# A change to a kernel

A Trainium2 kernel in raw Bass. Each change is traced through the code before it is run; then its result is given, and at the end why.

## The inputs

From the reference program:

~~~python
D_MODEL = 1024
BATCH = 1
SEQ = 512
DEPTH = 2
D_FF = 4 * D_MODEL
NORM_EPS = 1e-6
N_EVEN = (DEPTH + 1) // 2
N_ODD = DEPTH // 2
GDN_HEADS = 8
GDN_HEAD_DIM = 64
GDN_WIDTH = GDN_HEADS * GDN_HEAD_DIM
GDN_CONV = 4
GDN_CHUNK = 64
SC_WIDTH = D_MODEL - GDN_WIDTH
SC_CONV = 3
EVEN_IN = 4 * GDN_WIDTH + 2 * GDN_HEADS + 3 * SC_WIDTH
NSA_HEADS = 16
NSA_HEAD_DIM = D_MODEL // NSA_HEADS
NSA_KV_GROUPS = 4
NSA_HPG = NSA_HEADS // NSA_KV_GROUPS
NSA_KV_WIDTH = NSA_KV_GROUPS * NSA_HEAD_DIM
CMP_BLOCK = 32
CMP_STRIDE = 16
CMP_HIDDEN = 256
SEL_BLOCK = 64
N_SELECT = 16
WINDOW = 512
Q_BLOCK = 128
ODD_IN = NSA_HEADS * NSA_HEAD_DIM + 6 * NSA_KV_WIDTH + 3 * NSA_HEADS
ROPE_THETA = 500000.0
ROPE_DIM = NSA_HEAD_DIM // 4
N_HEADS = D_MODEL // 128
QK_NOPE_DIM = 64
QK_ROPE_DIM = 32
QK_HEAD_DIM = QK_NOPE_DIM + QK_ROPE_DIM
V_HEAD_DIM = 64
ATTN_WIDTH = N_HEADS * V_HEAD_DIM
Q_LORA_RANK = D_MODEL // 4
KV_LORA_RANK = D_MODEL // 4
ROPE_THETA_2 = 10000.0
N_BRANCHES = 2
def setup_inputs(seed=0):
    out = dict(first_inputs(seed))
    for name, value in second_inputs(seed + 1).items():
        if name != "x":
            out[name + "_2"] = value
    return out
def setup_inputs(seed=0):
    import zlib
    import numpy as np
    out = dict(_drawn_inputs(seed))
    spreads = {}
    factors = {'mix_norm': 4.146,
     'mlp_norm': 5.125,
     'final_norm': 5.281,
     'ev_o_norm': 8.0,
     'od_cmp_pos': 3.553,
     'norm_g_2': 4.035,
     'q_latent_g_2': 8.0,
     'kv_latent_g_2': 8.0,
     'w_uq_2': 3.502,
     'q_head_g_2': 8.0,
     'k_head_g_2': 8.0,
     'b_merge_2': 7.545}
    for name, (base, spread) in spreads.items():
        noise = np.random.default_rng([zlib.crc32(name.encode()), seed]).standard_normal(out[name].shape)
        drawn = base * np.exp(spread * noise) if base else spread * noise
        out[name] = jnp.asarray(drawn.astype(out[name].dtype))
    for name, factor in factors.items():
        out[name] = (out[name] * factor).astype(out[name].dtype)
    return out
~~~

## The kernel

This version passes the check below. Parts that the changes do not touch are left out, as marked.

~~~python
import numpy as np
from concourse import mybir
F32 = mybir.dt.float32
F32R = mybir.dt.float32r
BF16 = mybir.dt.bfloat16
ACT = mybir.ActivationFunctionType
ALU = mybir.AluOpType
AX = mybir.AxisListType.X
P = 128
T = 512
D = 1024
KT = D // P
NT = T // P
FF_PARTS = 4
RING = 3
TILES = 8
GEMM_BANKS = 4
EPS = 1e-6
GDN_H, GDN_D = 8, 64
NSA_H, NSA_D, NSA_G = 16, 64, 4
N_CMP = T // 16
KC_ROW = (T + 16) // 2
MLA_H, MLA_QK, MLA_NOPE, MLA_ROPE = 8, 96, 64, 32
FG = 4
ROPE_SWAP = np.roll(np.arange(MLA_ROPE), MLA_ROPE // 2)
LAYERS2 = 2
NEG = -1e30
NSA_HEADS = [4 * (2 * (j // 4) + s) + j % 4 for j in range(8) for s in range(2)]
def columns(widths):
    at, out = 0, {}
    for name, width in widths:
        out[name] = (at, width)
        at += width
    return out, at
COMMON, COMMON_N = columns([("ident", P), ("ones", P)])
# ... lines 36 to 38 left out
PHASE_N = max(PHASE0_N, PHASE1_N, PHASE2_N)
PARAMS, PARAMS_N = columns([
# ... lines 41 to 85 left out
def stream_of(inp):
    blocks = []
    def pad(w, cols):
        return np.pad(w, ((0, 0), (0, cols - w.shape[1])))
    def add(tiles):
        tiles = list(tiles)
        assert len(tiles) % TILES == 0
        for n in range(0, len(tiles), TILES):
            blocks.append(np.concatenate(tiles[n:n + TILES], 1))
    def out_major(w):
        return [w[k:k + P, m:m + P] for m in range(0, w.shape[1], P) for k in range(0, w.shape[0], P)]
    def in_major(w):
        return [w[k:k + P, m:m + P] for k in range(0, w.shape[0], P) for m in range(0, w.shape[1], P)]
    def mlp(layer):
        up, down = inp["w_up"][layer], inp["w_down"][layer]
        for q in range(FF_PARTS):
            add(out_major(up[:, q * D:(q + 1) * D]))
            add(out_major(down[q * D:(q + 1) * D]))
# ... lines 104 to 108 left out
    for m in range(4):
        for first in (2064 + 512, 2064 + 1024, 2064):
            add(out_major(w[:, first + m * P:first + (m + 1) * P]))
    w = inp["ev_w_out"][0]
    add(out_major(w[512:]))
# ... lines 114 to 125 left out
    ang = 2 * np.pi * (np.arange(T)[:, None] * np.arange(T)[None, :] % T) / T
    dft_t = [np.cos(ang).astype(np.float32), np.sin(ang).astype(np.float32)]
    for l in range(LAYERS2):
        w = inp["w_in_2"][l]
        cq, ckv, kpe, za, uf, zf, ga, gf = np.split(w, np.cumsum([256, 256, 32, 512, 512, 512, 1024]), axis=1)
        kpe = np.concatenate([np.zeros((D, MLA_NOPE), w.dtype), kpe, kpe[:, ROPE_SWAP]], 1)
        for part in (cq, ckv, kpe, uf):
            add(out_major(part))
        uq = inp["w_uq_2"][l].reshape(256, MLA_H, MLA_QK)
        add(out_major(np.concatenate([uq, uq[:, :, MLA_NOPE + ROPE_SWAP]], 2).reshape(256, MLA_H * P)))
        ukv = inp["w_ukv_2"][l].reshape(256, MLA_H, 2, 64)
        add(out_major(ukv[:, :, 0].reshape(256, 512)))
        add(in_major(ukv[:, :, 1].reshape(256, 512)))
        add(out_major(za))
        add(out_major(zf))
        add(b for k in range(NT) for part in dft_t for b in in_major(part[k * P:(k + 1) * P]))
        pa, pf = out_major(inp["w_attn_proj_2"][l]), out_major(inp["w_fourier_proj_2"][l])
        for m in range(KT):
            add(out_major(ga[:, m * P:(m + 1) * P]))
            add(out_major(gf[:, m * P:(m + 1) * P]))
            add(pa[4 * m:4 * m + 4] + pf[4 * m:4 * m + 4])
        add(out_major(inp["w_out_2"][l]))
    return np.ascontiguousarray(np.stack(blocks))
def parameter_array(inp):
    out = np.zeros((P, PARAMS_N), np.float32)
    def put(name, a, n=0):
        at = PARAMS[name][0] + n
        out[:a.shape[0], at:at + a.shape[1]] = a
    def tiles(v):
        return v.reshape(-1, P).T
    out[:, PARAMS["eps"][0]] = EPS
    for l in range(2):
        put("mix_norm", tiles(inp["mix_norm"][l]), l * KT)
        put("mlp_norm", tiles(inp["mlp_norm"][l]), l * KT)
    put("final_norm", tiles(inp["final_norm"]))
    put("conv", inp["ev_qkv_conv"][0].reshape(4, 12, P).transpose(2, 1, 0).reshape(P, 48))
    put("sc_conv", inp["ev_sc_conv"][0].reshape(3, 4, P).transpose(2, 1, 0).reshape(P, 12))
    put("o_norm", np.tile(inp["ev_o_norm"][0], 2)[:, None])
    put("a_log", inp["ev_a_log"][0][:, None])
    put("dt_bias", inp["ev_dt_bias"][0][:, None])
    put("cmp_pos", inp["od_cmp_pos"][0].reshape(16, P).T)
    for k in range(2):
        put("cmp_k_w2", np.tile(inp["od_cmp_k_w2"][0][k * P:(k + 1) * P], (1, 2)), k * P)
        put("cmp_v_w2", inp["od_cmp_v_w2"][0][k * P:(k + 1) * P], k * NSA_D)
    for l in range(LAYERS2):
        put("norm2", tiles(inp["norm_g_2"][l]), l * KT)
        put("q_latent", tiles(inp["q_latent_g_2"][l]), l * 2)
        put("kv_latent", tiles(inp["kv_latent_g_2"][l]), l * 2)
        for name in ("q_head", "k_head"):
            gain = inp[name + "_g_2"][l]
            put(name, np.concatenate([gain, gain[MLA_NOPE + ROPE_SWAP]])[:, None], l)
        for branch in range(2):
            put("merge", tiles(inp["b_merge_2"][l, branch]), (l * 2 + branch) * KT)
    return out
L2_ORDER = [4, 5, 6, 7, 0, 1, 2, 3]
BESIDE = {2: [("gT",)], 3: [("gc",)], 4: [("gl",)], 5: [("gcr",)], **{6 + p: [("bb", p)] for p in range(4)}, 10: []}
for n, i in enumerate(L2_ORDER):
    BESIDE[3 + n] = BESIDE[3 + n] + [("l2", i)]
BESIDE_V = [[("pcT", n) for n in range(NT) if k == (0, 1, 3, 5)[n]] + [("rope", k)] for k in range(KT)]
ROPE_KEYS = {0: (8, 9), 2: (10, 11)}
SCAN_OUT = [(0,), (1, 2), (3, 4), (5,), (6, 7)]
DECAYED = ("gcb", "qk", "kk")
NORMS = [0, 1, 2, 3, "final", 4, 5]
def plan_core():
    block, bank, split = {}, {}, {}
    uses, fills, turn, at = [0] * 8, [0] * 8, [0, 0], 0
    def use(key, pool):
        b = pool * GEMM_BANKS + turn[pool] % 4
        turn[pool] += 1
        take(key, b, key[0] in DECAYED + ("kt", "vt") or pool == 1 and key[0] not in ("l2", "on", "lat", "hs2"))
    def take(key, b, announced=True):
        bank[key] = (b, uses[b], fills[b])
        uses[b] += 1
        fills[b] += announced
    def gemm(keys, blocks):
        nonlocal at
        for key in keys:
            block[key] = (at, at + blocks - 1)
            use(key, 0)
        at += blocks
    def scratch(*key):
        use(key, 1)
    def splits(*keys):
        for key in keys:
            split[key] = len(split)
    def norm(n):
        scratch("ssq", n)
        if n != "final":
            splits(*[("h", n, k) for k in range(KT)])
    def each(name, *rest, n):
        for m in range(n):
            gemm([(name, *rest, m)], 1)
    def mlp(layer):
        norm(2 * layer + 1)
        for q in range(FF_PARTS):
            each("up", layer, q, n=KT)
            splits(*[("a", layer, q, m) for m in range(KT)])
            each("down", layer, q, n=KT)
    norm(0)
    gemm([("ab",)], 1)
    each("qkv", n=12)
    each("z", n=4)
    for i in range(4):
        for name in ("cg", "hs", "bg"):
            gemm([(name, i)], 1)
        splits(("yb", i))
    for t in range(12):
        for key in BESIDE.get(t, ()):
            scratch(*key)
    for name in DECAYED:
        for s in range(2):
            use((name, s), 0)
    for p in range(4):
        for level in range(7):
            for name in (("y", "dx") if level else ("xt",)):
                for s in range(2):
                    scratch(name, 2 * p + s, level)
            if p == 0 and 1 <= level <= NT:
                use(("kt", level - 1), 0)
                use(("vt", level - 1), 0)
            if p < 3 and 1 <= level <= 2:
# ... lines 247 to 261 left out
    for m in range(0, KT, 2):
        gemm([("outb", m), ("outb", m + 1)], 1)
    for p in range(4):
        scratch("on", p)
    splits(*[("ya", p) for p in range(4)])
    for m in range(0, KT, 2):
        gemm([("out", 0, m), ("out", 0, m + 1)], 1)
# ... lines 269 to 340 left out
def halves(a, level, odd):
    return a.rearrange("p (g two e) -> p two g e", two=2, e=2 ** level)[:, odd]
def grouped(a, level):
    return a.rearrange("p (g e) -> p g e", e=2 ** level)
class Core:
    pass
def place(nc, c):
    at = (nc.sbuf_base + 63) // 64 * 64
    top = nc.sbuf_usable_end
    def put(name, shape, offset, dtype=F32):
        size = (4 * int(np.prod(shape[1:])) + 31) // 32 * 32
        assert offset + size <= top, (name, offset + size - top)
        return nc.alloc_sbuf_tensor_at(name, shape, dtype, offset=offset), offset + size
# ... lines 354 to 394 left out
    c.tok, o = put("tok", [P, 8, 32], o)
    c.S, o = put("S", [P, 4, GDN_D], o)
    MT_0, o = put("MT_0", [P, 2, T], o)
    c.notyet16, o = put("notyet16", [P, P], o, BF16)
# ... lines 399 to 457 left out
def add_semaphores(nc, ctx, c):
    def sem(name):
        return ctx.enter_context(nc.semaphore(name))
# ... lines 461 to 472 left out
    c.block_used = sem("block_used")
    c.split_src = sem("split_src")
    c.split_hi = sem("split_hi")
    c.split_lo = sem("split_lo")
# ... lines 477 to 523 left out
def program_tensor(pe, nc, c, block, bank, split):
# ... lines 525 to 527 left out
    def claim(key):
        b, n, _ = bank[key]
        if n:
            pe.wait_ge(c.bank_read[b], n)
        return c.psum[b]
    def fill(key):
        return c.bank_filled[bank[key][0]]
    def read(key):
        b, n, _ = bank[key]
        pe.wait_ge(c.bank_read[b], n + 1)
    def three(out, w_hi, w_lo, x_hi, x_lo, first, last):
        mm(out, w_hi, x_lo, start=first, stop=False)
        mm(out, w_lo, x_hi, start=False, stop=False)
        return mm(out, w_hi, x_hi, start=False, stop=last)
    def gemm(key, x_hi, x_lo, tile0=0, needs=None, cols=T, view=None):
        out = claim(key)[:, 0:cols]
        if view:
            out = view(out)
        for k in range(len(x_hi)):
            b, t = block[key][0] + (tile0 + k) // TILES, (tile0 + k) % TILES
            if k == 0 or t == 0:
                pe.wait_ge(c.w_lo_ready, b + 1)
            if needs:
                needs(k)
            w = slice(t * P, t * P + P)
            ins = three(out, c.w_hi[:, b % RING, w], c.w_lo[:, b % RING, w], x_hi[k], x_lo[k],
                        k == 0, k == len(x_hi) - 1)
            if t == TILES - 1:
                ins.then_inc(c.block_used, 1)
    def token_major(keys, x_hi, x_lo, n_in, needs=None, beside=None):
        outs = [claim(key) for key in keys]
        first, last = block[keys[0]]
        for k in range(n_in):
            b, half = first + k // 2, k % 2
            if half == 0:
                pe.wait_ge(c.w_lo_ready, b + 1)
# ... lines 564 to 574 left out
    def sum_squares(key, over, n=1, rows=P):
        out = claim(key)
        for k in range(n):
            i = sums[0]
            pe.wait_ge(c.sq_ready, i + 1)
            mm(out[0:rows, :], over, c.sq[0:rows, i % 2, :], start=k == 0, stop=k == n - 1).then_inc(c.sq_used, 1)
            sums[0] += 1
    def norm_sum(n):
        i = NORMS.index(n)
        out = claim(("ssq", n))
        pe.wait_ge(c.norm_sum, (i + 1) * (KT - 1))
        mm(out[:, :], ones, c.norm[:, i % 2, :], start=True, stop=True).then_inc(fill(("ssq", n)), 1)
    def tiles(t, n=KT, first=0):
        return [t[:, first + k, :] for k in range(n)]
    def parted(*key, first=0):
        return lambda k: pe.wait_ge(c.split_lo, split[(*key, first + k)] + 1)
    h_hi, h_lo = tiles(c.h_hi), tiles(c.h_lo)
    a_hi, a_lo = tiles(c.a_hi), tiles(c.a_lo)
    def mlp(layer):
        n = 2 * layer + 1
        for q in range(FF_PARTS):
            for m in range(KT):
                gemm(("up", layer, q, m), h_hi, h_lo, needs=parted("h", n) if q == m == 0 else None)
                if q == m == 0:
                    norm_sum(n)
            for m in range(KT):
                gemm(("down", layer, q, m), a_hi, a_lo, needs=parted("a", layer, q) if m == 0 else None)
# ... lines 602 to 658 left out
    for p in range(4):
# ... lines 660 to 666 left out
        for level in range(1, 6):
# ... lines 668 to 675 left out
            if p == 0 and level <= NT:
                ch = level - 1
                for name, first in (("kt", 4), ("vt", 8)):
                    out = claim((name, ch))
                    for n in range(4):
                        ins = nc.tensor.transpose(out[:, n * P:n * P + P], c.qkv[:, first + n, ch * P:ch * P + P], ident)
                    ins.then_inc(fill((name, ch)), 1)
            if p < 3:
# ... lines 684 to 705 left out
        for s in range(2):
            out = claim(("dx", 2 * p + s, 6))
            read(("y", 2 * p + s, 6))
            for ch in range(NT):
                ins = mm(out[low, ch * 64:ch * 64 + 64], c.Y[high, s, ch * 64:ch * 64 + 64], c.XT[high, s, ch * P + 64:ch * P + P],
                         start=True, stop=True)
            ins.then_inc(fill(("dx", 2 * p + s, 6)), 1)
        for s in range(2):
            h = 2 * p + s
            out = claim(("u", h))
            read(("dx", h, 6))
            if p == s == 0:
                read(("kt", NT - 1))
                read(("vt", NT - 1))
            for ch, t in enumerate(chunks):
                ins = mm(out[:, ch * 64:ch * 64 + 64], c.XT[:, s, t], c.vb[:, ch, h * 64:h * 64 + 64], start=True, stop=True)
            ins.then_inc(fill(("u", h)), 1)
            out = claim(("w", h))
            for ch, t in enumerate(chunks):
                ins = mm(out[64 * s:64 * s + 64, t], c.kbe[:, ch, h * 64:h * 64 + 64], c.XT[:, s, t], start=True, stop=True)
            ins.then_inc(fill(("w", h)), 1)
    for p in range(4):
        out = claim(("eg", p))
        mm(out[:, :], k0["pair_row"][0:8, p * P:p * P + P], c.gc_row[0:8, :], start=True, stop=True)\
            .then_inc(fill(("eg", p)), 1)
    def short_half(tiles_out):
        for m in tiles_out:
            gemm(("outb", m), a_hi[4:8], a_lo[4:8], tile0=4 * (m % 2), needs=parted("yb") if m == 0 else None)
    for h in range(GDN_H):
        read(("w", h))
    pe.wait_ge(c.qe_ready, 4)
    for ch, t in enumerate(chunks):
        if ch:
            read(("ds", ch - 1))
            for s in range(2):
                out, r = claim(("ws", ch, s)), slice(64 * s, 64 * s + 64)
                for p in range(4):
                    ins = mm(out[:, p * 64:p * 64 + 64], c.wT[r, p, t], c.S[r, p, :], start=True, stop=True)
                ins.then_inc(fill(("ws", ch, s)), 1)
        out = claim(("o", ch))
        if ch:
            read(("ws", ch, 1))
        else:
            pe.wait_ge(c.vnew_ready, 1)
        for h in range(GDN_H):
            r, p = slice(64 * (h % 2), 64 * (h % 2) + 64), h // 2
            o = out[r, p * P:p * P + P]
            if ch:
                mm(o, c.S[r, p, :], c.qkv[r, p, t], start=True, stop=False)
            ins = mm(o, c.vnew[:, h * 64:h * 64 + 64], (c.AT0, c.AT1)[h // 4][:, h % 4, t], start=ch == 0, stop=True)
        ins.then_inc(fill(("o", ch)), 1)
        out = claim(("ds", ch))
        for h in range(GDN_H):
            r, p = slice(64 * (h % 2), 64 * (h % 2) + 64), h // 2
            ins = mm(out[r, p * 64:p * 64 + 64], c.kd[:, ch, h * 64:h * 64 + 64], c.vnew[:, h * 64:h * 64 + 64],
                     start=True, stop=True)
        ins.then_inc(fill(("ds", ch)), 1)
        short_half(SCAN_OUT[ch])
    for p in range(4):
        sum_squares(("on", p), k0["blk64"])
    short_half(SCAN_OUT[NT])
    for m in range(KT):
        gemm(("out", 0, m), a_hi[0:4], a_lo[0:4], tile0=4 * (m % 2), needs=parted("ya") if m == 0 else None)
    mlp(0)
    gemm(("gl_gates",), h_hi, h_lo, needs=parted("h", 2))
    norm_sum(2)
    for name, n in (("kc", 2), ("vc", 2), ("q", 8)):
        for i in range(n):
            gemm((name, i), h_hi, h_lo)
    for kv in range(2):
        parted("kc", kv)(1)
        for m in range(2):
            rows = [[t[:, kv, :, pp:pp + 8 * (N_CMP - 1) + 1:8] for pp in range(16)] for t in (c.kc_hi, c.kc_lo)]
            gemm(("cmp1", kv, m), rows[0], rows[1], cols=5 * N_CMP,
                 view=lambda o: o.rearrange("p (g c) -> p g c", g=5))
    out = claim(("rcol",))
    pe.wait_ge(c.norm_ready, NORMS.index(2) + 1)
    for tt in range(NT):
        ins = mm(out[:, tt:tt + 1], c.norm[0:1, NORMS.index(2) % 2, tt * P:tt * P + P], ones[0:1, 0:1], start=True, stop=True)
    ins.then_inc(fill(("rcol",)), 1)
    out = claim(("gateT",))
    pe.wait_ge(c.gate_ready, 1)
    for tt in range(NT):
        ins = nc.tensor.transpose(out[:, 48 * tt:48 * tt + 48], c.gate_row[0:48, tt * P:tt * P + P], ident[0:48, 0:48])
    ins.then_inc(fill(("gateT",)), 1)
    gemm(("ks", 0), h_hi, h_lo)
    pa = {n: c.params[:, a:a + w] for n, (a, w) in PARAMS.items()}
    out = claim(("kcb",))
    read(("cmp1", 0, 0))
    read(("cmp1", 0, 1))
    for k in range(2):
        ins = mm(out[:, 0:P], pa["cmp_k_w2"][:, k * P:k * P + P], c.hid_k[:, k, :], start=k == 0, stop=k == 1)
    ins.then_inc(fill(("kcb",)), 1)
    gemm(("ks", 1), h_hi, h_lo)
    out = claim(("vcb",))
    read(("cmp1", 1, 0))
    read(("cmp1", 1, 1))
    for g in range(NSA_G):
        for k in range(2):
            ins = mm(out[:, g * 64:g * 64 + 64], c.hid_v[:, k, g * P:g * P + P], pa["cmp_v_w2"][:, k * 64:k * 64 + 64],
                     start=k == 0, stop=k == 1)
    ins.then_inc(fill(("vcb",)), 1)
    def block_scores(qt):
        out = claim(("sc", qt))
        for j in range(8):
            ins = mm(out[:, j * 64:j * 64 + 64], c.q[:, j, qt * P:qt * P + P], c.kcb[:, j // 4, :, :].rearrange("p s c -> p (s c)"),
                     start=True, stop=True)
        ins.then_inc(fill(("sc", qt)), 1)
    k1 = {n: c.phase1[:, a:a + w] for n, (a, w) in PHASE1.items()}
    pe.wait_ge(c.phase1_loaded, 16)
    def partners(i):
        out, src = claim(("rope", i)), c.q[:, i, :] if i < 8 else (c.ks, c.kw)[(i - 8) // 2][:, i % 2, :]
        if i >= 8:
            read((("ks", "kw")[(i - 8) // 2], i % 2))
        mm(out[:, :], k1["rot"], src, start=True, stop=True).then_inc(fill(("rope", i)), 1)
    read(("kcb",))
    read(("q", 7))
    for qt in range(NT):
        block_scores(qt)
        for i in ROPE_KEYS.get(qt, ()):
            partners(i)
        if qt < 2:
            gemm(("kw", qt), h_hi, h_lo)
    def beside_values(k):
        for name, i in BESIDE_V[k]:
            if name == "rope":
                partners(i)
                continue
            out = claim(("pcT", i))
            pe.wait_ge(c.cmp_p, i + 1)
            for n in range(4):
                ins = nc.tensor.transpose(out[:, n * P:n * P + P], c.cmp_e[:, i, n * P:n * P + P], ident)
            ins.then_inc(fill(("pcT", i)), 1)
# ... lines 839 to 884 left out
    for l in range(LAYERS2):
# ... lines 886 to 898 left out
        for i in range(4):
            gemm(("kn", l, i), cn_hi[2:4], cn_lo[2:4], tile0=2 * i, needs=parted("cn", l, first=2) if i == 0 else None)
        for batch in range(4):
            for h in range(4):
# ... lines 903 to 949 left out
        outs = [claim(("f", l, g)) for g in range(FG)]
        first = block[("f", l, 0)][0]
        for g in range(FG):
            for tt in range(NT):
                read(("dd", l, g, tt))
        for tt in range(NT):
            pe.wait_ge(c.w_lo_ready, first + tt + 1)
            for part in range(2):
                w, d = slice(part * T, part * T + T), slice(part * P, part * P + P)
                for g in range(FG):
                    slot = (first + tt) % RING
                    ins = three(outs[g][:, :], c.d_hi[:, tt, g, d], c.d_lo[:, tt, g, d], c.w_hi[:, slot, w], c.w_lo[:, slot, w],
                                tt == part == 0, tt == NT - 1 and part == 1)
# ... lines 963 to 971 left out
def x_final(eng, c, bank, n, k):
    if n == 0:
        eng.wait_ge(c.x_loaded[k // 2], 16)
        return
    if n == 4:
        eng.wait_ge(c.final_ready, k + 1)
        return
    key = {1: ("out", 0, k), 2: ("down", 0, FF_PARTS - 1, k), 3: ("out", 1, k), "final": ("down", 1, FF_PARTS - 1, k),
           5: ("out2", 0, k)}[n]
    b, use, _ = bank[key]
    eng.wait_ge(c.bank_read[b], use + 1)
def source_numbers(split):
    return {key: n for n, key in enumerate(k for k in split if k[0] in ("h", "ya", "cn", "m"))}
def program_scalar(act, nc, c, block, bank, split, n_blocks):
    f = nc.scalar.activation
    source = source_numbers(split)
    pa = {n: c.params[:, a:a + w] for n, (a, w) in PARAMS.items()}
    eps = pa["eps"]
    count = {"w": 0, "sq": 0, "used": 0, "rstd": 0, "step": 0, "norm_sq": 0}
    reader = [None, None]
    def weights(upto):
        while count["w"] <= min(upto, n_blocks - 1):
            b = count["w"]
            act.wait_ge(c.raw_loaded[b % RING], 16 * (b // RING + 1))
            if b >= RING:
                act.wait_ge(c.block_used, b - RING + 1)
            f(c.w_hi[:, b % RING, :], c.raw[:, b % RING, :], ACT.Copy).then_inc(c.w_hi_ready, 1)
            count["w"] += 1
    def product(key):
        weights(block[key][1] + 2)
        act.wait_ge(c.block_used, block[key][1] + 1)
        return c.psum[bank[key][0]]
    def filled(key):
        b, _, n = bank[key]
        act.wait_ge(c.bank_filled[b], n + 1)
        return c.psum[b]
    def read(key):
        b, n, _ = bank[key]
        act.wait_ge(c.bank_read[b], n + 1)
    def release(key):
        return c.bank_read[bank[key][0]]
    def step(ins):
        ins.then_inc(c.scalar_step, 1)
        count["step"] += 1
        act.wait_ge(c.scalar_step, count["step"])
    def square_buffer(i, sem, value):
        if reader[i % 2]:
            act.wait_ge(*reader[i % 2])
        reader[i % 2] = (sem, value)
        return c.sq[:, i % 2, :]
    def square(src, rows=P):
        i = count["sq"]
        f(square_buffer(i, c.sq_used, i + 1)[0:rows, :], src, ACT.Square).then_inc(c.sq_ready, 1)
        count["sq"] += 1
    def log_mean(dst, key, width, n=1, rows=P):
        count["used"] += n
        act.wait_ge(c.sq_used, count["used"])
        f(dst, c.psum[bank[key][0]][0:rows, :], ACT.Ln, bias=eps[0:rows, :], scale=1.0 / width).then_inc(release(key), 1)
    def rstds(keys, width, n=1):
        outs = [c.rstd[:, (count["rstd"] + i) % 2, :] for i in range(len(keys))]
        for key, out in zip(keys, outs):
            log_mean(out, key, width, n)
        for key, out in zip(keys, outs):
            read(key)
            f(out, out, ACT.Exp, scale=-0.5).then_inc(c.rstd_ready, 1)
        count["rstd"] += len(keys)
    def hi(key, dst, after=None):
        if after:
            read(after)
        elif key in source:
            act.wait_ge(c.split_src, source[key] + 1)
        f(dst, c.stage[:, split[key] % 3, :], ACT.Copy).then_inc(c.split_hi, 1)
    def norm_tile(n, k, split_too=True):
# ... lines 1045 to 1056 left out
    def norm_root(n):
        out = c.norm[:, NORMS.index(n) % 2, :]
        f(out, filled(("ssq", n))[:, :], ACT.Ln, bias=eps, scale=1.0 / D).then_inc(release(("ssq", n)), 1)
        read(("ssq", n))
        f(out, out, ACT.Exp, scale=-0.5).then_inc(c.norm_ready, 1)
    def products_before_norm(n, *key):
        for m in range(KT):
            passed(*key, m)
            if m:
                norm_tile(n, m - 1)
        norm_tile(n, KT - 1)
    def passed(*key):
        weights(block[key][1] + 2)
    def mlp(layer):
        weights(block[("up", layer, 0, 0)][1] + 2)
        norm_root(2 * layer + 1)
        for q in range(FF_PARTS):
            for m in range(KT):
                up, key, i = ("up", layer, q, m), ("a", layer, q, m), (layer * FF_PARTS + q) * KT + m
                passed(*up)
                read(up)
                act.wait_ge(c.split_lo, split[key] - 2)
                step(f(c.stage[:, split[key] % 3, :], c.relu[:, i % 2, :], ACT.Square))
                hi(key, c.a_hi[:, m, :])
            if q < FF_PARTS - 1:
                for m in range(KT):
                    passed("down", layer, q, m)
            else:
                products_before_norm((2, "final")[layer], "down", layer, q)
    act.dma_start(c.params[:, :], c.in_params).then_inc(c.params_loaded, 16)
    act.dma_start(c.common[:, :], c.in_common).then_inc(c.common_loaded, 16)
    act.dma_start(c.phase0[:, :], c.in_phase0).then_inc(c.phase0_loaded, 16)
    act.wait_ge(c.params_loaded, 16)
    for k in range(KT):
        norm_tile(0, k)
        if k == 0:
            weights(0)
    weights(block[("ab",)][1] + 2)
    norm_root(0)
    for i in range(12):
        passed("qkv", i)
        act.wait_ge(c.conv_ready, i + 1)
        f(c.qkv[:, i, :], c.qkv[:, i, :], ACT.Silu).then_inc(c.silu_done, 1)
    for i in range(4):
        passed("z", i)
        read(("z", i))
        f(c.z[:, i, :], c.z[:, i, :], ACT.Silu).then_inc(c.silu_done, 1)
    f(c.beta_row[0:8, :], c.beta_row[0:8, :], ACT.Sigmoid)
    step(f(c.e_row[0:8, :], c.e_row[0:8, :], ACT.Exp, scale=-1.0))
    f(c.tiny[0:8, 0:1], pa["a_log"][0:8, :], ACT.Exp).then_inc(c.a_exp_ready, 1)
    f(c.e_row[0:8, :], c.e_row[0:8, :], ACT.Ln, bias=c.common[0:8, P:P + 1]).then_inc(c.g_ln_ready, 1)
    for t in range(12):
        passed(("cg", "hs", "bg")[t % 3], t // 3)
        if t and t % 3 == 0:
            hi(("yb", t // 3 - 1), c.a_hi[:, 3 + t // 3, :], after=("bg", t // 3 - 1))
        n = t - 3
        if 0 <= n + 1 < 8:
            square(c.qkv[:, L2_ORDER[n + 1], :])
        if 0 <= n < 8:
            if n >= 2:
                act.wait_ge(c.l2_ready, n - 1)
            rstds([("l2", L2_ORDER[n])], 1.0)
    hi(("yb", 3), c.a_hi[:, 7, :], after=("bg", 3))
    act.wait_ge(c.ekd_in, 1)
    f(c.tok[:, 3, :], c.tok[:, 7, :], ACT.Exp).then_inc(c.ekd_ready, 1)
    f(c.tok[:, 4, :], c.tok[:, 2, :], ACT.Exp).then_inc(c.egt_ready, 1)
    def decays(p, s):
        h = 2 * p + s
        out = filled(("gcb", h))
        for ch in range(NT):
            t = slice(ch * P, ch * P + P)
            ins = f(c.MT[p % 2][:, s, t], out[:, t], ACT.Exp, bias=c.tok[:, 6, 8 * ch + h:8 * ch + h + 1])
        ins.then_inc(release(("gcb", h)), 1)
    decays(0, 0)
    decays(0, 1)
    for p in range(4):
        for level in range(7):
            for s in range(2):
                key, dst = (("y", 2 * p + s, level), c.Y) if level else (("xt", 2 * p + s, 0), c.X)
                part = (slice(64, P), slice(0, NT * 64)) if level == 6 else (slice(0, P), slice(0, T))
                f(dst[:, s, :][part], filled(key)[part], ACT.Copy).then_inc(release(key), 1)
            if p < 3 and 1 <= level <= 2:
                decays(p + 1, level - 1)
        for s in range(2):
            key, r = ("w", 2 * p + s), slice(64 * s, 64 * s + 64)
            f(c.wT[r, p, :], filled(key)[r, :], ACT.Copy).then_inc(release(key), 1)
    for p in range(4):
        f(c.egc[:, p, :], filled(("eg", p))[:, :], ACT.Exp).then_inc(release(("eg", p)), 1)
    for m in range(KT):
        passed("outb", m)
    read(("o", NT - 1))
    first = source[("ya", 0)]
    square(c.gdn_o[:, 0, :])
    square(c.gdn_o[:, 1, :])
    rstds([("on", 0), ("on", 1)], GDN_D)
    square(c.gdn_o[:, 2, :])
    square(c.gdn_o[:, 3, :])
    act.wait_ge(c.split_src, first + 2)
    rstds([("on", 2), ("on", 3)], GDN_D)
    for p in range(4):
        hi(("ya", p), c.a_hi[:, p, :])
    act.dma_start(c.phase1[:, :], c.in_phase1).then_inc(c.phase1_loaded, 16)
    products_before_norm(1, "out", 0)
    mlp(0)
    weights(block[("gl_gates",)][1] + 2)
    norm_root(2)
    read(("gl_gates",))
    f(c.gate_row[0:48, :], c.gate_row[0:48, :], ACT.Sigmoid).then_inc(c.gate_ready, 1)
    act.wait_ge(c.kc_pad, 2)
    for kv in range(2):
        f(c.kc_hi[:, kv, 4, 0:16], pa["cmp_pos"], ACT.Copy).then_inc(c.kc_hi_ready, 1)
        for i in range(2):
            key, bank_key = ("kc", kv, i), (("kc", "vc")[kv], i)
            passed(*bank_key)
            read(bank_key)
            tile = c.stage[:, split[key] % 3, :]
            for g in range(2):
                for s in range(2):
                    ins = f(c.kc_hi[64 * s:64 * s + 64, kv, 2 * i + g, 0:T // 2], tile[64 * g:64 * g + 64, s:T:2], ACT.Copy)
            ins.then_inc(c.split_hi, 1)
    passed("q", 7)
    for kv in range(2):
        for m in range(2):
            key, i = ("cmp1", kv, m), 2 * kv + m
            out = product(key)
            act.wait_ge(c.hid_bias, i + 1)
            dst, src = c.hid_k[:, m, :], out[:, 0:P]
            if kv:
                dst = c.hid_v[:, m, :].rearrange("p (g n c) -> p g n c", g=4, n=4)
                src = src.rearrange("p (g c) -> p g c", g=4).unsqueeze(2).to_broadcast([P, 4, 4, N_CMP])
            f(dst, src, ACT.Silu, bias=c.tiny[:, 8 + i:9 + i]).then_inc(release(key), 1)
    passed("ks", 0)
    key = ("kcb",)
    act.wait_ge(c.kcb_clear, 1)
    for s in range(2):
        rows = slice(64 * s, 64 * s + 64)
        src = filled(key)[rows, 0:P].rearrange("p (n s c) -> p n s c", s=2, c=N_CMP)[:, :, s]
        ins = f(c.kcb[rows, :, s, :], src, ACT.Copy)
    ins.then_inc(release(key), 1)
    passed("ks", 1)
    f(c.vcb[:, :, :].rearrange("p g d -> p (g d)"), filled(("vcb",))[:, 0:4 * NSA_D], ACT.Copy).then_inc(release(("vcb",)), 1)
    def block_exp(qt):
        act.wait_ge(c.cmp_shift, qt + 1)
        f(c.cmp_e[:, qt, :], c.cmp_s[:, qt, :], ACT.Exp).then_inc(c.cmp_exp, 1)
    def turned(qt):
        key = ("pcT", qt)
        f(c.pcT[:, :, qt * P:(qt + 1) * P], filled(key)[:, :].rearrange("p (i q) -> p i q", i=4), ACT.Copy)\
            .then_inc(release(key), 1)
    first = block[("v", 0)][0]
    passed("kw", 0)
    block_exp(0)
    passed("kw", 1)
    block_exp(1)
    weights(first + 2)
    block_exp(2)
    block_exp(3)
    turned(0)
    turned(1)
    weights(first + 3)
    turned(2)
    turned(3)
    passed("v", 0)
    items = [(j, s, qt) for j in range(8) for s in range(2) for qt in range(NT)]
    for i in range(len(items) + 2):
# ... lines 1221 to 1239 left out
    for l in range(LAYERS2):
        first = block[("cq", l, 0)][1]
        weights(first + 2)
        if l == 0:
            norm_root("final")
            weights(first + 3)
            for k in range(KT):
                norm_tile(4, k, split_too=False)
            weights(first + 4)
        norm_root(4 + l)
        for i in range(2):
            passed("ckv", l, i)
        passed("kpe", l, 0)
        passed("uf", l, 1)
        for which, name in enumerate(("cq", "ckv")):
            for i in range(2):
                read((name, l, i))
                square(c.c[:, 2 * which + i, :])
        passed("uf", l, 2)
        rstds([("lat", l, 0), ("lat", l, 1)], 2 * P, 2)
        passed("uf", l, 3)
        for i in range(4):
            hi(("cn", l, i), c.cn_hi[:, i, :])
        for h in range(MLA_H):
            key = ("uq", l, h)
            f(c.q2[:, h, :], product(key)[:, :], ACT.Copy).then_inc(release(key), 1)
        passed("kn", l, 3)
        def square_head(batch, i):
            h = 4 * (batch % 2) + i
            if batch < 2:
                read(("uq", l, h))
            else:
                read(("kn", l, h // 2))
                act.wait_ge(c.kpe_ready, l + 1)
            square((c.q2, c.k2)[batch // 2][0:MLA_QK, h, :], MLA_QK)
# ... lines 1275 to 1279 left out
        for batch in range(4):
# ... lines 1281 to 1295 left out
            for z in (2 * batch, 2 * batch + 1):
                passed(("za", "zf")[z // 4], l, z % 4)
            if batch < 3:
                square_head(batch + 1, 2)
# ... lines 1300 to 1322 left out
        for m in range(KT):
            for branch, name in enumerate(("ga", "gf")):
                key, at, gate = (name, l, m, 0), (l * 2 + branch) * KT + m, c.sig[:, 2 * (m % 2) + branch, :]
                passed(*key)
                read(key)
                f(gate, gate, ACT.Sigmoid, bias=pa["merge"][:, at:at + 1]).then_inc(c.sig_ready, 1)
            passed("yf2", l, m)
            if m:
                hi(("m", l, m - 1), c.m_hi[:, m - 1, :])
# ... lines 1332 to 1334 left out
        else:
            for m in range(KT):
                passed("out2", l, m)
def program_vector(dve, nc, c, block, bank, split):
    v = nc.vector
    tt_op, stt = v.tensor_tensor, v.scalar_tensor_tensor
    source = source_numbers(split)
    pa = {n: c.params[:, a:a + w] for n, (a, w) in PARAMS.items()}
    ident = c.common[:, 0:P]
    count = {"step": 0, "rstd": 0, "norm_sq": 0, "norm_sum": 0}
    def product(key):
        dve.wait_ge(c.block_used, block[key][1] + 1)
        return c.psum[bank[key][0]]
    def filled(key):
        b, _, n = bank[key]
        dve.wait_ge(c.bank_filled[b], n + 1)
        return c.psum[b]
    def read(key):
        b, n, _ = bank[key]
        dve.wait_ge(c.bank_read[b], n + 1)
    def release(key):
        return c.bank_read[bank[key][0]]
    def step(ins):
        ins.then_inc(c.vector_step, 1)
        count["step"] += 1
        dve.wait_ge(c.vector_step, count["step"])
    def rstd(rows=P):
        dve.wait_ge(c.rstd_ready, count["rstd"] + 1)
        count["rstd"] += 1
        return c.rstd[0:rows, (count["rstd"] - 1) % 2, :]
    def stage(key, writes=True):
        if writes and split[key] >= 3:
            dve.wait_ge(c.split_lo, split[key] - 2)
        return c.stage[:, split[key] % 3, :]
    def lo(key, hi, dst):
        dve.wait_ge(c.split_hi, split[key] + 1)
        tt_op(dst, stage(key, False), hi.bitcast(F32), ALU.subtract).then_inc(c.split_lo, 1)
    def norm_tile(n, k, gain=None):
        h, slot = 4 if n == "final" else n, NORMS.index(n) % 2
        if k < KT:
            x_final(dve, c, bank, n, k)
            if gain:
                v.tensor_scalar(stage(("h", h, k)), c.x[:, k, :], gain(k), None, ALU.mult).then_inc(c.split_src, 1)
        if k:
            count["norm_sq"] += 1
            if k > 1:
                add_square(slot)
            if gain:
                lo(("h", h, k - 1), c.h_hi[:, k - 1, :], c.h_lo[:, k - 1, :])
    def add_square(slot):
        i = count["norm_sum"]
        dve.wait_ge(c.norm_sq, count["norm_sq"])
        if i % (KT - 1):
            dve.wait_ge(c.norm_sum, i)
        tt_op(c.norm[:, slot, :], c.norm[:, slot, :], c.sq[:, i % 2, :], ALU.add).then_inc(c.norm_sum, 1)
        count["norm_sum"] += 1
    def gains(name, first):
        return lambda k: pa[name][:, first + k:first + k + 1]
    def root(n):
        i = NORMS.index(n)
        dve.wait_ge(c.norm_ready, i + 1)
        return c.norm[:, i % 2, :]
    def sums_before_norm(n, gain, *key):
        for m in range(KT):
            add_to_x((*key, m), m)
            norm_tile(n, m, gain)
        norm_tile(n, KT, gain)
    def add_to_x(key, m):
        out = product(key)
        tt_op(c.x[:, m, :], c.x[:, m, :], out[:, :], ALU.add).then_inc(release(key), 1)
    def mlp(layer, next_norm, gain):
        r = root(2 * layer + 1)
        for q in range(FF_PARTS):
            for m in range(KT + 1):
                if m < KT:
                    i, key = (layer * FF_PARTS + q) * KT + m, ("up", layer, q, m)
                    stt(c.relu[:, i % 2, :], product(key)[:, :], 0.0, r, ALU.max, ALU.mult).then_inc(release(key), 1)
                if m:
                    lo(("a", layer, q, m - 1), c.a_hi[:, m - 1, :], c.a_lo[:, m - 1, :])
            if q < FF_PARTS - 1:
                for m in range(KT):
                    add_to_x(("down", layer, q, m), m)
            else:
                sums_before_norm(next_norm, gain, "down", layer, q)
# ... lines 1419 to 1447 left out
    for t in range(13):
        for key in BESIDE.get(t - 1, ()):
            if key[0] == "l2":
                y = c.qkv[:, key[1], :]
                if key[1] < 4:
                    stt(y, y, GDN_D ** -0.5, rstd(), ALU.mult, ALU.mult).then_inc(c.l2_ready, 1)
                else:
                    tt_op(y, y, rstd(), ALU.mult).then_inc(c.l2_ready, 1)
# ... lines 1456 to 1500 left out
    def by_head(a):
        return a.rearrange("p (h d) -> p h d", h=GDN_H)
    def token_major(ch):
        def per_token(n):
            return c.tok[:, n, 8 * ch:8 * ch + 8].unsqueeze(2).to_broadcast([P, GDN_H, GDN_D])
        key = ("kt", ch)
        out = by_head(filled(key)[:, :])
        tt_op(by_head(c.kd[:, ch, :]), out, per_token(3), ALU.mult)
        tt_op(by_head(c.kbe[:, ch, :]), out, per_token(5), ALU.mult).then_inc(release(key), 1)
        key = ("vt", ch)
        tt_op(by_head(c.vb[:, ch, :]), by_head(filled(key)[:, :]), per_token(1), ALU.mult).then_inc(release(key), 1)
    def by_chunk(a):
        return a.rearrange("p (n i) -> p n i", n=NT)
    def level_mask(level):
        a = PHASE0["levels"][0] + level * P
        return c.phase0[:, a:a + P].unsqueeze(1).to_broadcast([P, NT, P])
    eye = ident.unsqueeze(1).to_broadcast([P, NT, P])
    def decay(p, name):
        for s in range(2):
            h, key = 2 * p + s, (name, 2 * p + s)
            decays = c.MT[p % 2][:, s, :]
            read(("gcb", h) if name == "qk" else ("qk", h))
            dst = decays if name == "kk" else (c.AT0, c.AT1)[h // 4][:, h % 4, :]
            tt_op(dst, filled(key)[:, :], decays, ALU.mult).then_inc(release(key), 1)
    decay(0, "qk")
    decay(0, "kk")
    for p in range(4):
        for s in range(2):
            if p:
                filled(("w", 2 * p - 2 + s))
            read(("kk", 2 * p + s))
            step(tt_op(by_chunk(c.ML[:, s, :]), by_chunk(c.MT[p % 2][:, s, :]), level_mask(0), ALU.mult))
            tt_op(by_chunk(c.XT[:, s, :]), eye, by_chunk(c.ML[:, s, :]), ALU.subtract).then_inc(c.xt_ready, 1)
        for level in range(7):
            for s in range(2):
                if level < 5:
                    if level:
                        filled(("y", 2 * p + s, level))
                    else:
                        dve.wait_ge(c.xt_ready, 2 * p + s + 1)
                    tt_op(by_chunk(c.ML[:, s, :]), by_chunk(c.MT[p % 2][:, s, :]), level_mask(level + 1), ALU.mult).then_inc(c.ml_ready, 1)
            for s in range(2) if level else ():
                key = ("dx", 2 * p + s, level)
                out, x, xt = filled(key), halves(c.X[:, s, :], level, 0), halves(c.XT[:, s, :], level, 1)
                if level < 6:
                    tt_op(x, x, grouped(out[:, 0:256], level), ALU.subtract)
                    tt_op(xt, xt, grouped(out[:, 256:T], level), ALU.subtract).then_inc(release(key), 1)
                else:
                    tt_op(xt[0:64], xt[0:64], grouped(out[0:64, 0:256], level), ALU.subtract).then_inc(release(key), 1)
            if p == 0 and 1 <= level <= NT:
                token_major(level - 1)
            if p < 3 and 3 <= level <= 4:
                decay(p + 1, DECAYED[level - 2])
        for s in range(2):
            key, h = ("u", 2 * p + s), 2 * p + s
            v.tensor_copy(c.u[:, :, h * 64:h * 64 + 64], filled(key)[:, 0:256].rearrange("p (n d) -> p n d", n=NT))\
                .then_inc(release(key), 1)
    for p in range(4):
        read(("eg", p))
        tt_op(c.qkv[:, p, :], c.qkv[:, p, :], c.egc[:, p, :], ALU.mult).then_inc(c.qe_ready, 1)
    for ch in range(NT):
        if ch:
            for s in range(2):
                key = ("ws", ch, s)
                half = [a.rearrange("p (a s d) -> p s a d", s=2, d=GDN_D)[:, s] for a in (c.vnew[:, :], c.u[:, ch, :])]
                out = filled(key)[:, 0:256].rearrange("p (a d) -> p a d", a=4)
                tt_op(half[0], half[1], out, ALU.subtract).then_inc(release(key), 1)
        else:
            read(("u", GDN_H - 1))
            v.tensor_copy(c.vnew[:, :], c.u[:, 0, :]).then_inc(c.vnew_ready, 1)
        t = slice(ch * P, ch * P + P)
        key = ("ds", ch)
        out = filled(key)[:, 0:256].rearrange("p (a d) -> p a d", a=4)
        if ch:
            read(("ds", ch - 1))
            step(tt_op(c.S[:, :, :], c.S[:, :, :], c.egc[:, :, ch * P + P - 1:ch * P + P].to_broadcast([P, 4, GDN_D]), ALU.mult))
            tt_op(c.S[:, :, :], c.S[:, :, :], out, ALU.add).then_inc(release(key), 1)
        else:
            v.tensor_copy(c.S[:, :, :], out).then_inc(release(key), 1)
        key = ("o", ch)
        v.tensor_copy(c.gdn_o[:, :, t], filled(key)[:, :].rearrange("p (a i) -> p a i", a=4)).then_inc(release(key), 1)
        for m in SCAN_OUT[ch - 1] if ch else ():
            add_to_x(("outb", m), m)
    for p in range(5):
        if p < 4:
            r, y = rstd(), c.gdn_o[:, p, :]
            read(("o", NT - 1))
            step(stt(y, y, pa["o_norm"], r, ALU.mult, ALU.mult))
            dve.wait_ge(c.silu_done, 12 + p + 1)
            tt_op(stage(("ya", p)), y, c.z[:, p, :], ALU.mult).then_inc(c.split_src, 1)
        if p:
            lo(("ya", p - 1), c.a_hi[:, p - 1, :], c.a_lo[:, p - 1, :])
    for m in SCAN_OUT[NT - 1] + SCAN_OUT[NT]:
        add_to_x(("outb", m), m)
    sums_before_norm(1, gains("mlp_norm", 0), "out", 0)
    mlp(0, 2, gains("mix_norm", KT))
    v.memset(c.kc_hi[:, :, :, :].bitcast(F32), 0.0).then_inc(c.kc_pad, 1)
    v.memset(c.kc_lo[:, :, :, :].bitcast(F32), 0.0).then_inc(c.kc_pad, 1)
    v.memset(c.kcb[:, :, :, :], 0.0).then_inc(c.kcb_clear, 1)
    r = root(2)
    key = ("gl_gates",)
    tt_op(c.gate_row[0:48, :], product(key)[0:48, :], r[0:48, :], ALU.mult).then_inc(release(key), 1)
    dve.wait_ge(c.kc_pad, 2)
    for n in range(5):
        if n < 4:
            kv, i = n // 2, n % 2
            bank_key = (("kc", "vc")[kv], i)
            tt_op(stage(("kc", kv, i)), product(bank_key)[:, :], r, ALU.mult).then_inc(release(bank_key), 1)
        if n:
            kv, i = (n - 1) // 2, (n - 1) % 2
            key = ("kc", kv, i)
            if i == 0:
                dve.wait_ge(c.kc_hi_ready, kv + 1)
                tt_op(c.kc_lo[:, kv, 4, 0:16], pa["cmp_pos"], c.kc_hi[:, kv, 4, 0:16].bitcast(F32), ALU.subtract)
            dve.wait_ge(c.split_hi, split[key] + 1)
            for g in range(2):
                for s in range(2):
                    rows = slice(64 * s, 64 * s + 64)
                    ins = tt_op(c.kc_lo[rows, kv, 2 * i + g, 0:T // 2], stage(key, False)[64 * g:64 * g + 64, s:T:2],
                                c.kc_hi[rows, kv, 2 * i + g, 0:T // 2].bitcast(F32), ALU.subtract)
            ins.then_inc(c.split_lo, 1)
    for i in range(8):
        stt(c.q[:, i, :], product(("q", i))[:, :], NSA_D ** -0.5, r, ALU.mult, ALU.mult).then_inc(release(("q", i)), 1)
    for kv in range(2):
        for m in range(2):
            i = 8 + 2 * kv + m
            v.tensor_copy(c.tiny[:, i:i + 1], product(("cmp1", kv, m))[:, P:P + 1]).then_inc(c.hid_bias, 1)
    v.tensor_copy(c.tiny[:, 20:24], filled(("rcol",))[:, 0:NT]).then_inc(release(("rcol",)), 1)
    v.tensor_copy(c.gate[:, :, :].rearrange("p a b -> p (a b)"), filled(("gateT",))[:, 0:NT * 48]).then_inc(release(("gateT",)), 1)
    read(("gateT",))
    def key_tile(name, i):
        dst = {"ks": c.ks, "kw": c.kw}[name]
        tt_op(dst[:, i, :], product((name, i))[:, :], r, ALU.mult).then_inc(release((name, i)), 1)
    def by_block(a):
        return a.rearrange("p (h c) -> p h c", h=NSA_H)
    def block_shift(qt):
        a = PHASE1["cmp_mask"][0] + qt * N_CMP
        top, scores = c.stat[:, 4 * qt, :], by_block(c.cmp_s[:, qt, :])
        mask = c.phase1[:, a:a + N_CMP].unsqueeze(1).to_broadcast([P, NSA_H, N_CMP])
        tt_op(scores, by_block(filled(("sc", qt))[:, :]), mask, ALU.add).then_inc(release(("sc", qt)), 1)
        read(("sc", qt))
        step(v.reduce_max(top, scores, axis=AX))
        step(v.tensor_scalar(top, top, -1e20, None, ALU.max))
        tt_op(scores, scores, top.unsqueeze(2).to_broadcast([P, NSA_H, N_CMP]), ALU.subtract).then_inc(c.cmp_shift, 1)
    def block_probs(qt):
        total, inverse, scale = [c.stat[:, 4 * qt + n, :] for n in (1, 2, 3)]
        e = by_block(c.cmp_e[:, qt, :])
        dve.wait_ge(c.cmp_exp, qt + 1)
        step(v.reduce_sum(total, e, axis=AX))
        step(v.tensor_scalar(total, total, 1e-30, None, ALU.max))
        step(v.reciprocal(inverse, total))
        step(tt_op(scale, inverse, c.gate[:, qt, 0:NSA_H], ALU.mult))
        tt_op(e, e, scale.unsqueeze(2).to_broadcast([P, NSA_H, N_CMP]), ALU.mult).then_inc(c.cmp_p, 1)
# ... lines 1654 to 1657 left out
    def rotate(i):
        key, b = ("rope", i), 2 * (i % 2)
        y = c.q[:, i, :] if i < 8 else (c.ks, c.kw)[(i - 8) // 2][:, i % 2, :]
        out = filled(key)
        tt_op(c.rope_t[:, b, :], y, k1["cos"], ALU.mult)
        tt_op(c.rope_t[:, b + 1, :], out[:, :], k1["sin"], ALU.mult).then_inc(release(key), 1)
        read(key)
        tt_op(y, c.rope_t[:, b, :], c.rope_t[:, b + 1, :], ALU.add).then_inc(c.rope_ready, 1)
# ... lines 1666 to 1718 left out
    for l in range(LAYERS2):
# ... lines 1720 to 1735 left out
        def group_out(g):
            key = ("uf", l, g)
            tt_op(c.u_f[:, g, :], product(key)[:, :], r, ALU.mult).then_inc(release(key), 1)
        group_out(0)
        group_out(1)
        for i in range(5):
            if i < 4:
                if i % 2 == 0:
                    root_c = rstd()
                w = pa[("q_latent", "kv_latent")[i // 2]][:, 2 * l + i % 2:2 * l + i % 2 + 1]
                stt(stage(("cn", l, i)), c.c[:, i, :], w, root_c, ALU.mult, ALU.mult).then_inc(c.split_src, 1)
            if i:
                lo(("cn", l, i - 1), c.cn_hi[:, i - 1, :], c.cn_lo[:, i - 1, :])
# ... lines 1749 to 1813 left out
        for m in range(KT + 1):
            if m < KT:
# ... lines 1816 to 1824 left out
                read(("yf2", l, m))
                tt_op(stage(("m", l, m)), g[0], g[1], ALU.add).then_inc(c.split_src, 1)
            if m:
                lo(("m", l, m - 1), c.m_hi[:, m - 1, :], c.m_lo[:, m - 1, :])
        if l < LAYERS2 - 1:
            sums_before_norm(5 + l, gains("norm2", (l + 1) * KT), "out2", l)
        else:
            for m in range(KT):
                add_to_x(("out2", l, m), m)
def count_squares(l):
    before = 8 + 4
    return before + (l + 1) * 4 + l * 2 * MLA_H
def build(nc, in_x, in_weights, in_common, in_phase0, in_phase1, in_phase2, in_params, out):
# ... lines 1838 to 1841 left out
    with ctx:
# ... lines 1843 to 1845 left out
        c.psum = [ctx.enter_context(nc.psum_tensor(f"bank{i}", [P, T], F32)) for i in range(8)]
# ... lines 1847 to 1869 left out
        def _(pool):
            def low_part(slot):
                return nc.gpsimd.tensor_tensor(c.w_lo[:, slot, :], c.raw[:, slot, :], c.w_hi[:, slot, :].bitcast(F32),
                                               ALU.subtract)
            with pool.Fori(0, n_blocks // RING) as turn:
                for slot in range(RING):
                    pool.wait_ge(c.w_hi_ready, turn * RING + slot + 1)
                    low_part(slot).then_inc(c.w_lo_ready, 1)
            for b in range(n_blocks // RING * RING, n_blocks):
                pool.wait_ge(c.w_hi_ready, b + 1)
                low_part(b % RING).then_inc(c.w_lo_ready, 1)
        @blocks.scalar
        def _(act):
            program_scalar(act, nc, c, block, bank, split, n_blocks)
        @blocks.vector
        def _(dve):
            program_vector(dve, nc, c, block, bank, split)
        @blocks.tensor
        def _(pe):
            program_tensor(pe, nc, c, block, bank, split)
def kernel(**inputs):
# ... lines 1891 to 1899 left out
    args = [nc.dram_tensor(name, a.shape, F32, kind="ExternalInput").ap() for name, a in arrays.items()]
    out = nc.dram_tensor("out", (D, T), F32, kind="ExternalOutput").ap()
# ... lines 1902 to 1905 left out
~~~

## The check

Each version is built for the chip and then run in the instruction-level simulator with its race detector on. The run must end, and the outputs must be finite and agree with the reference within bounds. A version can fail by a data race, a semaphore race, a deadlock, NaN or inf, wrong values, a read of memory that it has not written, or a refusal by the build. The simulator fills memory that was never written with NaN and refuses most reads of bytes that still belong to an earlier tile.

## Change 1, to the kernel above

~~~diff
--- before.py
+++ after.py
@@ -183,7 +183,7 @@
     BESIDE[3 + n] = BESIDE[3 + n] + [("l2", i)]
 BESIDE_V = [[("pcT", n) for n in range(NT) if k == (0, 1, 3, 5)[n]] + [("rope", k)] for k in range(KT)]
 ROPE_KEYS = {0: (8, 9), 2: (10, 11)}
-SCAN_OUT = [(0,), (1, 2), (3, 4), (5,), (6, 7)]
+SCAN_OUT = [(0,), (1,), (2, 3), (), (4, 5), (6, 7)]
 DECAYED = ("gcb", "qk", "kk")
 NORMS = [0, 1, 2, 3, "final", 4, 5]
 def plan_core():
@@ -763,7 +763,8 @@
         short_half(SCAN_OUT[ch])
     for p in range(4):
         sum_squares(("on", p), k0["blk64"])
-    short_half(SCAN_OUT[NT])
+        if p % 2:
+            short_half(SCAN_OUT[NT + p // 2])
     for m in range(KT):
         gemm(("out", 0, m), a_hi[0:4], a_lo[0:4], tile0=4 * (m % 2), needs=parted("ya") if m == 0 else None)
     mlp(0)
@@ -1142,18 +1143,18 @@
             f(c.wT[r, p, :], filled(key)[r, :], ACT.Copy).then_inc(release(key), 1)
     for p in range(4):
         f(c.egc[:, p, :], filled(("eg", p))[:, :], ACT.Exp).then_inc(release(("eg", p)), 1)
-    for m in range(KT):
+    for m in range(KT - 2):
         passed("outb", m)
     read(("o", NT - 1))
-    first = source[("ya", 0)]
     square(c.gdn_o[:, 0, :])
     square(c.gdn_o[:, 1, :])
     rstds([("on", 0), ("on", 1)], GDN_D)
     square(c.gdn_o[:, 2, :])
     square(c.gdn_o[:, 3, :])
-    act.wait_ge(c.split_src, first + 2)
-    rstds([("on", 2), ("on", 3)], GDN_D)
     for p in range(4):
+        if p == 2:
+            passed("outb", KT - 1)
+            rstds([("on", 2), ("on", 3)], GDN_D)
         hi(("ya", p), c.a_hi[:, p, :])
     act.dma_start(c.phase1[:, :], c.in_phase1).then_inc(c.phase1_loaded, 16)
     products_before_norm(1, "out", 0)
@@ -1582,6 +1583,9 @@
         for m in SCAN_OUT[ch - 1] if ch else ():
             add_to_x(("outb", m), m)
     for p in range(5):
+        if p == 2:
+            for m in SCAN_OUT[NT - 1] + SCAN_OUT[NT]:
+                add_to_x(("outb", m), m)
         if p < 4:
             r, y = rstd(), c.gdn_o[:, p, :]
             read(("o", NT - 1))
@@ -1590,7 +1594,7 @@
             tt_op(stage(("ya", p)), y, c.z[:, p, :], ALU.mult).then_inc(c.split_src, 1)
         if p:
             lo(("ya", p - 1), c.a_hi[:, p - 1, :], c.a_lo[:, p - 1, :])
-    for m in SCAN_OUT[NT - 1] + SCAN_OUT[NT]:
+    for m in SCAN_OUT[NT + 1]:
         add_to_x(("outb", m), m)
     sums_before_norm(1, gains("mlp_norm", 0), "out", 0)
     mlp(0, 2, gains("mix_norm", KT))
~~~

### Trace

1. Diff, hunk by hunk.
- `SCAN_OUT` becomes six entries: 0:(0,), 1:(1,), 2:(2,3), 3:(), 4:(4,5), 5:(6,7). It sets where `outb` products run on TensorE and where `add_to_x` runs on VectorE.
- TensorE: `short_half(SCAN_OUT[4])` moves after the second `sum_squares`, and entry 5 after the fourth. Touches `outb` banks, `block_used`, `sq_used`.
- ScalarE: `passed("outb", m)` runs for m = 0..5; m = 7 moves to p == 2 in the `ya` loop; `rstds` for `on` 2 and 3 moves there; `wait_ge(c.split_src, first + 2)` and `first` go.
- VectorE: `add_to_x` of entries 3 and 4 happens at p == 2.
- VectorE: the tail adds entry 5 only.

2. Coverage. TensorE runs 0; 1; 2,3; none; then 4,5; 6,7. VectorE adds 0 at ch 1, 1 at ch 2, 2,3 at ch 3, 4,5 at p = 2, and 6,7 at the end. Each m appears once per engine in ascending order, matching `for m in range(0, KT, 2): gemm([("outb", m), ("outb", m + 1)], 1)`. `SCAN_OUT[NT + p // 2]` gives index 4 at p = 1 and 5 at p = 3, both in range.

3. Blocks. Call the pairs B0..B3, so B3 = B0 + 3. `block_used` moves only at `t == TILES - 1`, which an even m (tiles 0..3) never reaches and an odd m (tiles 4..7) does. So `product(("outb", 0))` waits for `outb` 1 too. Does VectorE at ch 1 deadlock on this? By then it has released `ws`, `ds` and `o` of ch 1, so TensorE can finish `ds` 1 and go on to `short_half((1,))`. At ch 2, `outb` 1 is already covered. At ch 3, `outb` 2 and 3 need B1, which TensorE issues at its ch 2. No wait points forward past work VectorE still owes.

4. Banks. `outb` takes pool 0, banks in rotation of four, so 4 follows 0, 5 follows 1, 6 follows 2, 7 follows 3. Plan lines 247 to 261 are left out; the printed `take` flag announces pool 0 keys only for `DECAYED`, `kt` and `vt`, and `ws`, `o`, `ds` are read through `filled`, which agrees with pool 1. `claim(("outb", 4))` needs the add of 0 (VectorE ch 1), 5 needs that of 1 (ch 2), 6 and 7 those of 2 and 3 (ch 3). All of these precede the `ya` loop. Each read comes after `block_used` of its pair, so PE writing and VectorE reading one bank do not overlap.

5. Weight ring, the first ScalarE stretch. `passed("outb", 5)` calls `weights(B2 + 2)`, that is B0 + 4. For that block the wait is `block_used >= b - RING + 1`, which equals B0 + 2: B0 and B1 used, so `outb` 3 finished. TensorE does that at ch 2 without any square. Would the old bound, m = 7, have hung? `weights(B3 + 2)` needs `block_used >= B3`, so `outb` 5, which now sits behind `sum_squares` 0 and 1, which need ScalarE's squares. The hunk stops at `KT - 2`, so the cycle is absent. B2 and B3 are both converted in this first stretch, so `w_lo_ready` for `outb` 4 to 7 does not depend on later ScalarE work.

6. ScalarE from there: `read(("o", 3))`, squares 0 and 1, `rstds` on 0 and 1. Its `log_mean` waits `sq_used`, raised by TensorE's p = 0 and 1; the claims of those `on` banks need only scan reads. Squares 2 and 3 reuse the two `c.sq` buffers; `square_buffer` waits the recorded `sq_used` of squares 0 and 1. Nothing here needs `outb` 4 or 5.

7. Removed wait. `act.wait_ge(c.split_src, first + 2)` kept `on` 2 and 3 from overwriting the two `c.rstd` slots before VectorE used them. With eight `l2` uses before, `on` 0 and 1 sit in slots 0 and 1, and 2 and 3 return there. Is that protection lost? Before p == 2, ScalarE runs `hi(("ya", 0))` and `hi(("ya", 1))`, with `act.wait_ge(c.split_src, source[key] + 1)`. For `ya` 1 this is `source[("ya", 0)] + 2`, the same value. The counted `tt_op` is issued after `step(stt(...))`, so the `rstd` read has completed. The hazard is closed by that wait. The name `first` is next read after `first = block[("v", 0)][0]`, so no stale name remains in the printed code.

8. The p = 2 rendezvous.
- VectorE p = 0 makes `ya` 0; p = 1 makes `ya` 1, then `lo(("ya", 0))`, which needs ScalarE's `hi(("ya", 0))`. ScalarE needs only `split_src` for it.
- VectorE p = 2 waits B2 used. TensorE runs `outb` 4 and 5 after `sum_squares` 1, whose inputs came in step 6.
- ScalarE p = 2: `passed("outb", 7)` waits `block_used >= B3`, which the same `outb` 5 supplies, then `sq_used` for `on` 2 and 3, which TensorE produces right after.
- VectorE's third `rstd()` then passes.

No engine waits on one that waits back.

9. Stage ring. `stage(("ya", 3))` needs `split_lo` past `ya` 0, done at p = 1. `ya` 0 to 2 reuse slots of `yb` 1 to 3. `lo(("ya", 1))` at p = 2 and `lo(("ya", 3))` at p = 4 wait on `split_hi` in unchanged order, so the counters stay single-producer and monotone.

10. Earlier `a_hi` writes. ScalarE now writes `a_hi[:, 0]` and `[:, 1]` while TensorE may run `outb` 4 to 7. Those read `a_hi[4:8]` and `a_lo[4:8]`, disjoint tiles. `place` is partly left out; any overlay cannot be judged, though scan readers have finished by `sum_squares` 1. The `phase1` load still follows all `on` sums, hence the last `blk64` read.

11. `c.x` ordering. VectorE adds to `c.x[:, m, :]` again for `out`. The Trainium skill's page on VectorE says that the drain does not make a same-engine read after write safe. Here `claim(("out", 0, m))` waits the bank's earlier reads, which include `outb` m and m + 4, and `product` of `out` waits on TensorE behind it. So even the tail adds of 6 and 7 reach their `out` adds through a semaphore chain.

12. Weighing. No fault was met. The riskiest new access is ScalarE's refill of the `c.rstd` slots without its explicit wait, closed by the `split_src` wait in `hi(("ya", 1))`. The riskiest wait is the weight ring around `outb` 5, closed by the `KT - 2` bound. Remaining doubt lies in left-out plan and placement lines. The forecast is that the version passes.

Verdict before the run: it passes the check (chance of passing: 92 in 100).

### Result

The version passed the check.

## Why change 1 passed

A near version deadlocked:

~~~text
DeadlockException: Deadlock detected!
simulate(): machine quiescent with 11 timeline(s) still parked — deadlock:
  Core 0: PE waits for ACT, ACT waits for PE.
  The program has branches, so an instruction said to be still to come may never run.
  Core 0: PE is stuck at I-9305 (Matmult, kernel.py:580): sq_ready (Sem137) is 8 and must be >= 9. ACT I-663 (Activation, kernel.py:1025) would add 1, but comes 2 instructions after I-660, where ACT is stuck; 43 more instructions would add to it.
[cut]
~~~

From that version to this one:

~~~diff
--- before.py
+++ after.py
@@ -1144,5 +1144,5 @@
     for p in range(4):
         f(c.egc[:, p, :], filled(("eg", p))[:, :], ACT.Exp).then_inc(release(("eg", p)), 1)
-    for m in range(KT):
+    for m in range(KT - 2):
         passed("outb", m)
     read(("o", NT - 1))
@@ -1154,4 +1154,5 @@
     for p in range(4):
         if p == 2:
+            passed("outb", KT - 1)
             rstds([("on", 2), ("on", 3)], GDN_D)
         hi(("ya", p), c.a_hi[:, p, :])
~~~

The easiest place to break is the weight ring on ScalarE. `SCAN_OUT` now leaves `outb` 4 and 5 until after the second `sum_squares`, while the old list ran `outb` 5 in the scan. `outb` 6 and 7 share block B3, and `passed` on either calls `weights` up to B3 + 2. There `act.wait_ge(c.block_used, b - RING + 1)` asks for B3, so `outb` 5 must be finished. TensorE reaches `outb` 5 only after two squares that ScalarE issues later. `range(KT - 2)` stops at `outb` 5, whose highest wait is B0 + 2, met by `outb` 3. `passed("outb", KT - 1)` comes at p == 2, after all four squares.

The near version kept `range(KT)` and lacked the later `passed`. Its message shows PE held at `sq_ready` 8 of 9. Eight is the count of `l2` squares, so PE stood at the first `on` sum. ACT was stuck at I-660, ahead of I-663, which would add the ninth. The printed part does not name ACT's semaphore, but it says that ACT waits for PE, and by the code `block_used` is the only semaphore raised by PE that is still short where ACT stands. The deciding rule comes from the code's in-order queues and semaphore counts, and the message confirms the cycle. The chip was not run.

The trace in hindsight. Step 5 decided it: it computed the wait of B3 behind `outb` 5 and named the cycle that the near version then showed; step 8 followed the moved `passed` to its release. Step 11 is false in "which include `outb` m and m + 4": that holds for m = 0 to 3. For m = 4 to 7 there is no m + 4, and the bank's earlier users include `outb` m and m - 4. Its conclusion stands, since `outb` 6 and 7 are still among them. Steps 4 and 6 leaned on left-out plan lines and step 10 on left-out placement; the pass shows no fault there in the simulator.

To carry over. When matmuls are moved behind sums that another engine feeds, recompute every weight-ring wait that engine makes before feeding them: block b needs `block_used` of b - RING + 1, so prefetching two blocks ahead waits for the block just before the one named.
